# A change to a kernel

A Trainium2 kernel in raw Bass. Each change is traced through the code before it is run; then its result is given, and at the end why.

## The inputs

From the reference program:

~~~python
D_MODEL = 1024
BATCH = 1
SEQ = 256
DEPTH = 2
DEC_BATCH = 8
DEC_SEQ = 16
PAST_LEN = 512
CHUNK = 64
QBLK = 128
N_MIXERS = 2
N_MLA = (DEPTH + 1) // 2
N_RET = DEPTH // 2
MLA_HEADS = D_MODEL // 128
QK_NOPE = 128
QK_ROPE = 64
V_HEAD = 128
Q_LORA = 3 * D_MODEL // 8
KV_LORA = D_MODEL // 4
MLA_SCALE = (QK_NOPE + QK_ROPE) ** -0.5
RET_HEADS = 4
RET_DK = D_MODEL // RET_HEADS
RET_DV = 2 * D_MODEL // RET_HEADS
FFN_DIM = 256 * ((8 * D_MODEL // 3 + 255) // 256)
EPS = 1e-6
ROPE_THETA = 10000.0
kernel_name = 'mla_retention_macaron_stream_step'
_drawn_inputs = setup_inputs
def setup_inputs(seed: int = 0) -> dict:
    key = jax.random.key(seed)
    ks = iter(jax.random.split(key, 40))
    D, F = D_MODEL, FFN_DIM
    def nrm(shape, scale=1.0):
        return jax.random.normal(next(ks), shape, jnp.float32) * scale
    def gain(shape):
        return 1.0 + 0.01 * jax.random.normal(next(ks), shape, jnp.float32)
    return {
        'x_prompt': nrm((BATCH, SEQ, D)),
        'x_sample': nrm((DEC_BATCH, DEC_SEQ, D)),
        'cache_ckv': nrm((N_MLA, DEC_BATCH, PAST_LEN, KV_LORA)),
        'cache_kpe': nrm((N_MLA, DEC_BATCH, PAST_LEN, QK_ROPE)),
        'state_ret': nrm((N_RET, DEC_BATCH, RET_HEADS, RET_DK, RET_DV)),
        'norm_ffn1': gain((DEPTH, D)),
        'w_ffn1_gate': nrm((DEPTH, D, F), D ** -0.5),
        'w_ffn1_up': nrm((DEPTH, D, F), D ** -0.5),
        'w_ffn1_down': nrm((DEPTH, F, D), F ** -0.5),
        'norm_mix': gain((DEPTH, D)),
        'w_dq': nrm((N_MLA, D, Q_LORA), D ** -0.5),
        'q_norm': gain((N_MLA, Q_LORA)),
        'w_uq': nrm((N_MLA, Q_LORA, MLA_HEADS * (QK_NOPE + QK_ROPE)), Q_LORA ** -0.5),
        'w_dkv': nrm((N_MLA, D, KV_LORA + QK_ROPE), D ** -0.5),
        'kv_norm': gain((N_MLA, KV_LORA)),
        'w_uk': nrm((N_MLA, KV_LORA, MLA_HEADS, QK_NOPE), KV_LORA ** -0.5),
        'w_uv': nrm((N_MLA, KV_LORA, MLA_HEADS, V_HEAD), KV_LORA ** -0.5),
        'w_o_mla': nrm((N_MLA, MLA_HEADS * V_HEAD, D), (MLA_HEADS * V_HEAD) ** -0.5),
        'w_ret_in': nrm((N_RET, D, 2 * RET_HEADS * RET_DK + 2 * RET_HEADS * RET_DV), D ** -0.5),
        'ret_gn': gain((N_RET, RET_HEADS * RET_DV)),
        'w_ret_out': nrm((N_RET, RET_HEADS * RET_DV, D), (RET_HEADS * RET_DV) ** -0.5),
        'norm_ffn2': gain((DEPTH, D)),
        'w_ffn2_gate': nrm((DEPTH, D, F), D ** -0.5),
        'w_ffn2_up': nrm((DEPTH, D, F), D ** -0.5),
        'w_ffn2_down': nrm((DEPTH, F, D), F ** -0.5),
        'norm_final': gain((D,)),
    }
def setup_inputs(seed=0):
    import zlib
    import numpy as np
    out = dict(_drawn_inputs(seed))
    spreads = {}
    factors = {'norm_ffn1': 6.905,
     'norm_mix': 3.635,
     'q_norm': 8.0,
     'kv_norm': 5.83,
     'ret_gn': 64.0,
     'norm_ffn2': 21.911,
     'norm_final': 31.365}
    for name, (base, spread) in spreads.items():
        noise = np.random.default_rng([zlib.crc32(name.encode()), seed]).standard_normal(out[name].shape)
        drawn = base * np.exp(spread * noise) if base else spread * noise
        out[name] = jnp.asarray(drawn.astype(out[name].dtype))
    for name, factor in factors.items():
        out[name] = (out[name] * factor).astype(out[name].dtype)
    return out
~~~

## The kernel

This version passes the check below. Parts that the changes do not touch are left out, as marked.

~~~python
import math
from contextlib import ExitStack
import concourse.bass as bass
import numpy as np
from concourse import mybir
from concourse.alu_op_type import AluOpType as ALU
F32 = mybir.dt.float32
F32R = mybir.dt.float32r
ACT = mybir.ActivationFunctionType
AX = mybir.AxisListType
P = 128
D_MODEL, SEQ, DEPTH, DEC_BATCH, DEC_SEQ, PAST_LEN = 1024, 256, 2, 8, 16, 512
CHUNK, QBLK = 64, 128
MLA_HEADS, NOPE, ROPE, Q_LORA, KV_LORA = D_MODEL // 128, 128, 64, 3 * D_MODEL // 8, D_MODEL // 4
MLA_SCALE = (NOPE + ROPE) ** -0.5
RET_HEADS = 4
RET_DK, RET_DV = D_MODEL // RET_HEADS, 2 * D_MODEL // RET_HEADS
FFN_DIM = 256 * ((8 * D_MODEL // 3 + 255) // 256)
EPS = 1e-6
ROPE_THETA = 10000.0
T = SEQ + DEC_BATCH * DEC_SEQ
TT = T // P
KD = D_MODEL // P
KF = FFN_DIM // P
KQ = Q_LORA // P
KV = KV_LORA // P
# ... lines 27 to 33 left out
KV_GAIN = Q_GAIN + KQ
RET_GAIN = KV_GAIN + KV
NG = RET_GAIN + RET_HEADS * RET_DV // P
N_NORMS = 3 * DEPTH + 1
STORES = 3 * TT
def stream_kernel(nc, a, out):
    ctx = ExitStack()
    with ctx:
        def sb(name, shape, dt=F32, where=ctx):
            return where.enter_context(nc.sbuf_tensor(name, shape, dt))
# ... lines 44 to 49 left out
        def sem(name):
            if name not in sems:
                sems[name] = ctx.enter_context(nc.semaphore(name))
            return sems[name]
        X = sb("X", [P, KD, T])
        XH = sb("XH", [P, KD, T], F32R)
        XL = sb("XL", [P, KD, T], F32R)
        RAW = sb("RAW", [P, 2, SLOT])
        WH = sb("WH", [P, 2, SLOT], F32R)
        WL = sb("WL", [P, 2, SLOT], F32R)
        gains = sb("gains", [P, NG])
        ident = sb("ident", [P, P])
        ones = sb("ones", [P, P])
        rsb = sb("rsb", [P, T + TT])
# ... lines 64 to 67 left out
        bank = [ctx.enter_context(nc.psum_tensor(f"bank{i}", [P, 512], F32)) for i in range(8)]
        gate_ps, up_ps, down_ps, norm_ps, misc_ps = bank[0:2], bank[2:4], bank[4:6], bank[6], bank[7]
# ... lines 70 to 72 left out
            gs = sb("gs", [P, 2, T], F32, r)
# ... lines 74 to 82 left out
        hi_done, lo_done, multiplied = sem("hi_done"), sem("lo_done"), sem("multiplied")
# ... lines 84 to 108 left out
        def product(pe, ps, w, k, xh, xl, first, last):
            wh, wl = w(WH, k), w(WL, k)
            pe.matmul(ps, wh, xh, start=first, stop=False)
            pe.matmul(ps, wh, xl, start=False, stop=False)
            return pe.matmul(ps, wl, xh, start=False, stop=last)
# ... lines 114 to 196 left out
                self.gate_done, self.scaled = sem("gate_done"), sem("gate_scaled")
# ... lines 198 to 200 left out
            def slot(self, c):
                return c % 2
# ... lines 203 to 356 left out
                sp.dma_start(dst, ytok[:, t, :]).then_inc(sem("stored"), 16)
# ... lines 358 to 404 left out
        class Mla:
# ... lines 406 to 409 left out
            def look_act(self, act, q):
                c = self.c0 + q + 2
                if self.widths[q + 2]:
                    split_hi(act, c, c % 2, c // 2, self.widths[q + 2])
            def look_dve(self, dve, q):
                if self.widths[q + 2]:
                    split_lo(dve, self.c0 + q + 2, (self.c0 + q) % 2, self.widths[q + 2])
# ... lines 417 to 450 left out
                                sp.dma_start(dst, tok[:, t, lo:hi]).then_inc(sem("stored"), 16)
# ... lines 452 to 584 left out
                def turn(h):
                    pe.wait_ge(sem("m_pr"), 2 * (h + 1))
                    if h < 2:
                        pe.wait_ge(sem("m_tok"), TT)
                    if h >= 2:
                        pe.wait_ge(sem("m_prT"), h - 1)
                    for i in range(SC // P):
                        mm = pe.transpose(down_ps[h % 2][:, i * P:(i + 1) * P], pr[:, h % 2, i * P:(i + 1) * P], ident[:, :])
                    mm.then_inc(sem("m_prTurned"), 1)
# ... lines 594 to 655 left out
                def turn(b):
                    pe.wait_ge(sem("m_ps"), b + 1)
                    if b == 0:
                        pe.wait_ge(sem("m_ol"), MLA_HEADS)
                    if b >= 1:
                        pe.wait_ge(sem("m_psT"), 2 * b)
                    for k in range(NC + 1):
                        ps = down_ps[1][:, k * P:(k + 1) * P] if k < NC else norm_ps[:, 0:P]
                        mm = pe.transpose(ps, ps_[:, b % 2, k * P:(k + 1) * P], ident[:, :])
                    mm.then_inc(sem("m_psTurned"), 1)
# ... lines 666 to 692 left out
            def act(self, act):
# ... lines 694 to 714 left out
                for i in range(MLA_HEADS + 3):
# ... lines 716 to 725 left out
                    if 0 <= h < MLA_HEADS:
# ... lines 727 to 730 left out
                        for blk in range(NP):
                            n = (blk + 1) * QBLK
                            act.activation(pr[:, h % 2, at:at + n], up_ps[h % 2][:, at:at + n], ACT.Exp,
                                           bias=stat[:, h % 2, 2 + blk:3 + blk], scale=MLA_SCALE,
                                           accum_out=stat[:, h % 2, 4 + blk:5 + blk]).then_inc(sem("m_exp"), 1)
# ... lines 736 to 748 left out
                for i in range(DEC_BATCH + 3):
# ... lines 750 to 757 left out
                    if 0 <= b < DEC_BATCH:
                        act.wait_ge(sem("m_snegmax"), b + 1)
                        act.wait_ge(sem("m_zero"), b + 1)
                        act.activation(ps_[:, b % 2, PAST], up_ps[1][:, :], ACT.Exp, bias=stat[:, b % 2, 2:3], scale=MLA_SCALE,
                                       accum_out=stat[:, b % 2, 4:5]).then_inc(sem("m_sexp"), 1)
                        at = PAST_LEN + b * DEC_SEQ
                        act.activation(ps_[:, b % 2, at:at + DEC_SEQ], down_ps[0][:, 0:DEC_SEQ], ACT.Exp,
                                       bias=stat[:, b % 2, 2:3], scale=MLA_SCALE,
                                       accum_out=stat[:, b % 2, 5:6]).then_inc(sem("m_sexp"), 1)
# ... lines 767 to 779 left out
                act.wait_ge(sem("stored"), 16 * 2 * TT)
# ... lines 781 to 784 left out
            def dve(self, dve):
                c0 = self.c0
# ... lines 787 to 819 left out
                for g in range(4):
                    q = 3 + g
                    for part in range(3):
                        dve.wait_ge(*((multiplied, c0 + q + 1) if part == 2 else (sem("m_part0"), 3 + 2 * g + part + 1)))
                        dst = qn[:, 2 * g + part, :] if part < 2 else pe_raw[:, :]
# ... lines 825 to 834 left out
                for i in range(MLA_HEADS + 3):
# ... lines 836 to 841 left out
                    if 0 <= h < MLA_HEADS:
                        dve.wait_ge(sem("m_scores"), h + 1)
                        at = 0
# ... lines 845 to 855 left out
                        at = 0
# ... lines 857 to 861 left out
                for i in range(DEC_BATCH + 3):
                    b = i
                    if b < DEC_BATCH:
# ... lines 865 to 867 left out
                        dve.tensor_copy(kt[0:ROPE, b % 2, KV, :], up_ps[0][0:ROPE, :]).then_inc(sem("m_kt_dve"), 1)
# ... lines 869 to 875 left out
                    if 0 <= b < DEC_BATCH:
                        st = stat[:, b % 2, :]
                        dve.wait_ge(sem("m_sscores"), b + 1)
                        dve.tensor_reduce(st[:, 0:1], up_ps[1][:, :], AX.X, ALU.max).then_inc(sem("m_smax"), 1)
                        dve.tensor_reduce(st[:, 1:2], down_ps[0][:, 0:DEC_SEQ], AX.X, ALU.max).then_inc(sem("m_smax"), 1)
                        dve.wait_ge(sem("m_smax"), 3 * b + 2)
                        dve.tensor_tensor(st[:, 3:4], st[:, 0:1], st[:, 1:2], ALU.max).then_inc(sem("m_smax"), 1)
                        dve.wait_ge(sem("m_smax"), 3 * b + 3)
                        dve.tensor_scalar(st[:, 2:3], st[:, 3:4], -MLA_SCALE, None, ALU.mult).then_inc(sem("m_snegmax"), 1)
                        dve.wait_ge(sem("m_sexp"), 2 * (b + 1))
                        dve.tensor_tensor(st[:, 6:7], st[:, 4:5], st[:, 5:6], ALU.add).then_inc(sem("m_sinv"), 1)
                        dve.wait_ge(sem("m_sinv"), 2 * b + 1)
                        dve.reciprocal(st[:, 7:8], st[:, 6:7]).then_inc(sem("m_sinv"), 1)
                        dve.wait_ge(sem("m_sinv"), 2 * b + 2)
                        dve.tensor_scalar(ps_[:, b % 2, :], ps_[:, b % 2, :], st[:, 7:8], None, ALU.mult).then_inc(sem("m_ps"), 1)
                for i in range(2):
                    dve.wait_ge(sem("m_oh"), MLA_HEADS + i + 1)
                    dve.tensor_tensor(XL[:, 4 * i:4 * i + 4, SEQ:T], down_ps[i][:, :].rearrange("p (h n) -> p h n", h=4),
                                      XH[:, 4 * i:4 * i + 4, SEQ:T].bitcast(F32), ALU.subtract).then_inc(sem("m_ol"), 1)
                for g in range(KD // 2):
                    for part in range(2):
                        m = 2 * g + part
                        dve.wait_ge(*((multiplied, c0 + 7 + g + 1) if part else (sem("m_o_part0"), g + 1)))
# ... lines 899 to 901 left out
                dve.wait_ge(sem("stored"), 16 * 2 * TT)
# ... lines 903 to 905 left out
            def pool(self, pool):
                pool.wait_ge(multiplied, self.c0)
# ... lines 908 to 911 left out
                for name, src, n, total, ready in (("q", cq, KQ, acc_q, 0), ("kv", ckv, KV, acc_kv, KQ)):
                    for t in range(n):
# ... lines 914 to 916 left out
                        dst = sq[:, 0, :] if t else total[:, :]
                        pool.tensor_tensor(dst, src[:, t, :], src[:, t, :], ALU.mult)\
                            .then_inc(sem(f"m_sq_{name}" if t else f"m_acc_{name}"), 1)
                        if t:
                            pool.wait_ge(sem(f"m_sq_{name}"), t)
                            pool.tensor_tensor(total[:, :], total[:, :], sq[:, 0, :], ALU.add).then_inc(sem(f"m_acc_{name}"), 1)
                pool.wait_ge(sem("m_rope"), 3 + 3 * 4)
                pool.tensor_copy(qps[:, :, :, :], qp[:, :, SEQ:T].rearrange("p h (b q) -> p b h q", b=DEC_BATCH))\
                    .then_inc(sem("m_qps"), 1)
                for b in range(DEC_BATCH):
                    if b == 0:
                        pool.wait_ge(sem("m_prT"), MLA_HEADS)
                        pool.wait_ge(sem("m_ol"), MLA_HEADS)
                    if b >= 2:
                        pool.wait_ge(sem("m_psTurned"), b - 1)
# ... lines 932 to 938 stand in the diff
        with ExitStack() as r:
            rtab = sb("rtab", [P, 2, T], F32, r)
            rturn = sb("rturn", [P, 2, T], F32, r)
            hc = sb("hc", [P, HC], F32, r)
            rot4 = sb("rot4", [P, 4, T], F32, r)
            qT = sb("qT", [P, D, T], F32, r)
            kT = sb("kT", [P, D, T], F32, r)
            kz = sb("kz", [P, 4, RET_DK], F32, r)
            vt = sb("vt", [P, TT, HV], F32, r)
# ... lines 948 to 956 stand in the diff
            zf = sb("zf", [P, 2, T], F32, r)
            zh = sb("zh", [P, E, T], F32R, r)
# ... lines 959 to 969 stand in the diff
            def look_dve(self, dve, h, q):
                split_lo(dve, self.c0 + q + 2 + self.PER * h, (self.c0 + q) % 2, SLOT)
            def sp(self, sp):
                win = a["w_ret_in"][0].rearrange("(k p) n -> p k n", p=P)
                wout = a["w_ret_out"][0].rearrange("(k p) n -> p k n", p=P)
                first, second = (0, KD * P), (KD * P, 2 * KD * P)
                k0, v0 = RET_HEADS * RET_DK, 2 * RET_HEADS * RET_DK
                g0 = v0 + RET_HEADS * HV
                def chunk(h, q, pieces):
# ... lines 979 to 997 stand in the diff
                    for j in range(2):
                        chunk(h, 4 + j, tiles(h * HV + (g0 + j * 2 * P)))
# ... lines 1000 to 1021 stand in the diff
            def pe(self, pe):
                pe.wait_ge(sem("xl"), KD * (self.s + 1))
                norm_sum_pe(pe, self.s)
                with pe.Fori(0, RET_HEADS) as h:
                    self.pe_head(pe, h)
            def pe_head(self, pe, h):
                c = self.c0 + self.PER * h
                def slot(q):
                    return (self.c0 + q) % 2
                def columns(q, banks, free=None):
                    pe.wait_ge(lo_done, c + (q + 1))
                    if free:
                        pe.wait_ge(*free)
                    for part, ps in enumerate(banks):
                        for k in range(KD):
                            mm = product(pe, ps[:, 0:T], lambda W, k: W[:, slot(q), (part * KD + k) * P:(part * KD + k + 1) * P],
                                         k, XH[:, k, :], XL[:, k, :], k == 0, k == KD - 1)
                        mm.then_inc(multiplied if part else sem("r_part"), 1)
                def values(q, banks, free=None):
                    pe.wait_ge(lo_done, c + (q + 1))
                    if free:
                        pe.wait_ge(*free)
                    for t, ps in enumerate(banks):
                        for k in range(KD):
                            wh, wl = WH[:, slot(q), k * 2 * P:(k + 1) * 2 * P], WL[:, slot(q), k * 2 * P:(k + 1) * 2 * P]
                            xh, xl = XH[:, k, t * P:(t + 1) * P], XL[:, k, t * P:(t + 1) * P]
                            pe.matmul(ps[:, 0:2 * P], xh, wh, start=(k == 0), stop=False)
# ... lines 1049 to 1170 stand in the diff
                    dve.wait_ge(self.stored[i], 16)
                    ins = dve.tensor_tensor(rturn[:, i, :], rtab[:, i, :], rsb[:, 0:T], ALU.mult)
                    ins.then_inc(sem("r_rturn"), 1)
                dve.wait_ge(sem("r_rturn"), 2)
                dve.tensor_copy(rst[:, 2, 3:4], ones[:, 0:1]).then_inc(self.x_done, 1)
                with dve.Fori(0, RET_HEADS) as h:
# ... lines 1177 to 1182 stand in the diff
                cos, sin = rturn[:, 0, :], rturn[:, 1, :]
                for i in range(2):
# ... lines 1185 to 1260 stand in the diff
                        pool.tensor_tensor(dst[:, 1, :], rot4[:, 1, :], rot4[:, 3, :], ALU.add).then_inc(sem("r_T"), 1)
                        if i == 0:
# ... lines 1263 to 1272 stand in the diff
        c_last = c_ret + Retention.PER * RET_HEADS
        whole, half = (SLOT, SLOT), (0, 0)
        phases = [Ffn(0, 0, 1, 0, 0, whole), Mla(1, c_mla, whole), Ffn(1, 0, 2, 2, c_mla + Mla.N_CHUNKS, whole),
                  Ffn(2, 1, 1, 3, c_mla + Mla.N_CHUNKS + C, whole), Retention(4, c_ret), Ffn(3, 1, 2, 5, c_last, half)]
        block = ctx.enter_context(nc.Block())
        @block.sync
# ... lines 1279 to 1286 stand in the diff
                if isinstance(ph, Retention):
                    ph.sp_end(sp)
            sp.wait_ge(sem("stored"), 16 * STORES)
        @block.gpsimd
        def _(pool):
            start_pool(pool)
            norm_sums_pool(pool, 0)
            for ph in phases:
# ... lines 1295 to 1313 left out
def constants():
# ... lines 1315 to 1320 left out
    turn, half = np.zeros((P, P), f), ROPE // 2
# ... lines 1322 to 1325 left out
    cos, sin = angles(ROPE)
    mla = np.concatenate([turn, np.tile(cos, (4, 1)), np.tile(sin, (4, 1))], axis=1)
    lg = np.log(f(1.0) - f(2.0) ** (-5.0 - np.arange(RET_HEADS, dtype=f))).astype(f).astype(np.float64)
    scale = RET_DK ** -0.5
# ... lines 1330 to 1364 left out
~~~

## The check

Each version is built for the chip and then run in the instruction-level simulator with its race detector on. The run must end, and the outputs must be finite and agree with the reference within bounds. A version can fail by a data race, a semaphore race, a deadlock, NaN or inf, wrong values, a read of memory that it has not written, or a refusal by the build. The simulator fills memory that was never written with NaN and refuses most reads of bytes that still belong to an earlier tile.

## Change 1, to the kernel above

~~~diff
--- before.py
+++ after.py
@@ -932,7 +932,9 @@
                     pool.memset(ps_[:, b % 2, NEW], 0.0).then_inc(sem("m_zero"), 1)
                 norm_sums_pool(pool, self.s + 1)
         HV, E, D = RET_DV, RET_DV // P, RET_DK // P
-        ST_SLOTS = 4
+        PAIR = 2 * DEC_SEQ
+        PAIRS = DEC_BATCH // 2
+        N_NEW = D * (DEC_BATCH + 1)
         HC = 4 * P + P + 8
         DECAY, XI, ZETA = slice(0, 4 * P), slice(4 * P, 5 * P), 5 * P
         G16 = ZETA + 4
@@ -948,9 +950,9 @@
             gt = sb("gt", [P, 2, T], F32, r)
             sg = sb("sg", [P, E, T], F32, r)
             at_ = sb("at_", [P, 4 * P], F32, r)
-            qz = sb("qz", [P, D, DEC_BATCH * (P + DEC_SEQ)], F32, r)
-            st = sb("st", [P, ST_SLOTS, D, HV], F32, r)
-            ns = sb("ns", [P, 2, D, HV], F32, r)
+            qz = sb("qz", [P, D, DEC_BATCH * PAIR], F32, r)
+            st = sb("st", [P, DEC_BATCH, D, HV], F32, r)
+            mark = sb("mark", [P, 5], F32, r)
             nsp = sb("nsp", [P, D, HV], F32, r)
             on = sb("on", [P, TT, HV], F32, r)
             rst = sb("rst", [P, 3, 4], F32, r)
@@ -959,11 +961,20 @@
             zl = sb("zl", [P, E, T], F32R, r)
         class Retention:
             PER = 8
-            STORES = (16 * (DEC_BATCH // 2 + 1), 16 * (DEC_BATCH // 2))
+            STORES = (16 * PAIRS, 16 * (PAIRS + 1))
             def __init__(self, s, c0):
                 self.s, self.c0 = s, c0
                 self.stored = (sem("r_stored0"), sem("r_stored1"))
+                self.st_in = (sem("r_st_in0"), sem("r_st_in1"))
                 self.x_base = 1 + KD * (RET_HEADS - 1)
+            Q_BANKS, K_BANKS = (bank[1], bank[7]), (bank[2], bank[3])
+            V_BANKS = ((bank[0], bank[4], bank[5]), (bank[6], bank[1], bank[7]))
+            TURNED_K, SCORES = (bank[2], bank[2], bank[3]), bank[4]
+            O_BANKS = (bank[5], bank[6], bank[7])
+            G_BANKS = (bank[0], bank[1], bank[0], bank[1])
+            NEW_BANKS = (bank[2:6] * 3) + [bank[2], bank[3], bank[4], bank[6], bank[7], bank[1]]
+            TURNED_O = (bank[6], bank[7], bank[0], bank[5])
+            OUT_BANKS = (bank[0], bank[5], bank[2], bank[3], bank[4], bank[6], bank[0], bank[5])
             def look_act(self, act, h, q):
                 c, s = self.c0 + q + 2, (self.c0 + q) % 2
                 split_hi(act, c + self.PER * h, s, c // 2 + self.PER // 2 * h, SLOT)
@@ -979,19 +990,9 @@
                     load(sp, self.c0 + q + self.PER * h, (self.c0 + q) % 2, pieces)
                 def tiles(col):
                     return [(first, win[:, :, bass.ds(col, P)]), (second, win[:, :, bass.ds(col + P, P)])]
-                def head_of(x, h):
-                    return x.rearrange("h (d p) e -> p (h d) e", p=P)[:, bass.ds(h * D, D), :]
-                def state(src, b):
-                    sp.dma_start(st[:, b % ST_SLOTS, :, :], src).then_inc(sem(f"r_st_in{b % ST_SLOTS}"), 16)
                 with sp.Fori(0, RET_HEADS) as h:
                     chunk(h, 0, tiles(h * RET_DK))
                     chunk(h, 1, tiles(h * RET_DK + k0))
-                    tables = a["c_ret"][:, bass.ds(h * HC, HC)]
-                    old = [head_of(a["state_ret"][0, b], h) for b in range(DEC_BATCH)]
-                    sp.wait_ge(self.x_done, KD * h + 1)
-                    sp.dma_start(hc[:, :], tables).then_inc(sem("r_hc_in"), 16)
-                    for b in range(ST_SLOTS):
-                        state(old[b], b)
                     for j in range(2):
                         w = win[:, :, bass.ds(h * HV + (v0 + j * 2 * P), 2 * P)]
                         chunk(h, 2 + j, [(first, w[:, 0:KD // 2, :]), (second, w[:, KD // 2:KD, :])])
@@ -1000,22 +1001,9 @@
                     for j in range(2):
                         w = wout[:, :, j * 4 * P:(j + 1) * 4 * P]
                         chunk(h, 6 + j, [(first, w[:, bass.ds(h * E, E // 2), :]), (second, w[:, bass.ds(h * E + E // 2, E // 2), :])])
-                    dst = head_of(out["new_state_prompt"][0, 0], h)
-                    new = [head_of(out["new_state_sample"][0, b], h) for b in range(DEC_BATCH)]
-                    sp.wait_ge(sem("r_ns"), 18 * h + 2)
-                    sp.dma_start(dst, nsp[:, :, :]).then_inc(self.stored[0], 16)
-                    for b in range(DEC_BATCH):
-                        sp.wait_ge(sem("r_ns"), 18 * h + (2 + 2 * (b + 1)))
-                        sp.dma_start(new[b], ns[:, b % 2, :, :]).then_inc(self.stored[b % 2], 16)
-                        if b + ST_SLOTS < DEC_BATCH:
-                            state(old[b + ST_SLOTS], b + ST_SLOTS)
             @property
             def x_done(self):
                 return sem(f"x_ready{self.s + 1}")
-            def sp_start(self, sp):
-                sp.wait_ge(multiplied, self.c0)
-                for i in range(2):
-                    sp.dma_start(rtab[:, i, :], a["c_rtab"][:, i * T:(i + 1) * T]).then_inc(self.stored[i], 16)
             def sp_end(self, sp):
                 for i in range(2):
                     sp.wait_ge(self.stored[i], self.STORES[i] * RET_HEADS + 16)
@@ -1049,122 +1037,158 @@
                             pe.matmul(ps[:, 0:2 * P], xh, wl, start=False, stop=False)
                             mm = pe.matmul(ps[:, 0:2 * P], xl, wh, start=False, stop=(k == KD - 1))
                         mm.then_inc(multiplied if t == TT - 1 else sem("r_part"), 1)
+                columns(0, self.Q_BANKS)
                 pe.wait_ge(self.x_done, KD * h + 1)
-                columns(0, (gate_ps[0], up_ps[0]))
-                columns(1, (gate_ps[1], up_ps[1]))
-                values(2, (down_ps[0], down_ps[1], norm_ps))
-                values(3, (gate_ps[0], up_ps[0], misc_ps), (sem("r_rot"), 8 * h + 4))
-                columns(4, (gate_ps[1], up_ps[1]), (sem("r_rot"), 8 * h + 8))
-                columns(5, (down_ps[0], down_ps[1]), (sem("r_v"), 6 * h + 3))
+                columns(1, self.K_BANKS)
+                values(2, self.V_BANKS[0])
+                values(3, self.V_BANKS[1], (sem("r_rot"), 8 * h + 4))
                 pe.wait_ge(sem("r_T"), 4 * h + 4)
-                pe.wait_ge(sem("r_v"), 6 * h + 6)
-                for t in range(TT):
-                    ps = (norm_ps, norm_ps, misc_ps)[t]
+                for t, ps in enumerate(self.TURNED_K):
                     for d in range(D):
                         at = (t % 2 * D + d) * P
                         mm = pe.transpose(ps[:, at:at + P], kT[:, d, t * P:(t + 1) * P], ident[:, :])
                 mm.then_inc(sem("r_k_turned"), 1)
+                pe.wait_ge(sem("r_v"), 6 * h + 2)
                 for at, ks, qs in ((0, slice(0, P), slice(0, SEQ)), (2 * P, slice(P, SEQ), slice(P, SEQ)),
                                    (3 * P, slice(SEQ, T), slice(SEQ, T))):
                     n = qs.stop - qs.start
                     for d in range(D):
-                        mm = pe.matmul(gate_ps[0][:, at:at + n], kT[:, d, ks], qT[:, d, qs], start=(d == 0), stop=(d == D - 1))
+                        mm = pe.matmul(self.SCORES[:, at:at + n], kT[:, d, ks], qT[:, d, qs], start=(d == 0), stop=(d == D - 1))
                 mm.then_inc(sem("r_scores"), 1)
+                o0, o1, os = self.O_BANKS
+                pe.wait_ge(sem("r_v"), 6 * h + 6)
+                pe.wait_ge(sem("r_qz"), D * h + D)
+                for odd in range(2):
+                    pe.wait_ge(self.st_in[odd], 16 * PAIRS * h + 16 * PAIRS)
+                    for d in range(D):
+                        for j in range(PAIRS):
+                            b = 2 * j + odd
+                            pe.matmul(os[j * PAIR:(j + 1) * PAIR, :], qz[:, d, b * PAIR:(b + 1) * PAIR], st[:, b, d, :],
+                                      start=(odd == 0 and d == 0), stop=False)
                 pe.wait_ge(sem("r_at"), h + 1)
-                pe.matmul(up_ps[0][:, :], at_[:, 0:P], vt[:, 0, :], start=True, stop=True)
-                pe.wait_ge(sem("r_gt"), 4 * h + 4)
-                pe.matmul(gate_ps[1][:, :], at_[:, P:2 * P], vt[:, 0, :], start=True, stop=False)
-                pe.matmul(gate_ps[1][:, :], at_[:, 2 * P:3 * P], vt[:, 1, :], start=False, stop=True).then_inc(sem("r_o"), 1)
-                ring = (norm_ps, misc_ps, down_ps[0])
-                pe.wait_ge(sem("r_kz"), 4 * h + 4)
+                pe.matmul(os[:, :], at_[:, 3 * P:4 * P], vt[:, 2, :], start=False, stop=True)
+                pe.matmul(o0[:, :], at_[:, 0:P], vt[:, 0, :], start=True, stop=True)
+                pe.matmul(o1[:, :], at_[:, P:2 * P], vt[:, 0, :], start=True, stop=False)
+                pe.matmul(o1[:, :], at_[:, 2 * P:3 * P], vt[:, 1, :], start=False, stop=True).then_inc(sem("r_o"), 1)
+                def new_states(part):
+                    odd, d = part // D, part % D
+                    if part == 0:
+                        pe.wait_ge(sem("r_kz"), 4 * h + 4)
+                        pe.wait_ge(sem("r_on"), TT * h + 1)
+                    for j in range(PAIRS):
+                        n = PAIRS * part + j
+                        if part:
+                            pe.wait_ge(sem("r_ns"), N_NEW * h + (n - PAIRS + 1))
+                        if part == 3 and j == 3:
+                            pe.wait_ge(sem("r_z"), E * h + 1)
+                        rows = slice(j * PAIR, (j + 1) * PAIR)
+                        pe.matmul(self.NEW_BANKS[n][:, :], kz[rows, 2 + odd, d * P:(d + 1) * P], vt[rows, 2, :],
+                                  start=True, stop=True).then_inc(sem("r_new"), 1)
+                def gate(n):
+                    q, part = 4 + n // 2, n % 2
+                    if part == 0:
+                        pe.wait_ge(lo_done, c + (q + 1))
+                    if n >= 2:
+                        pe.wait_ge(sem("r_gt"), E * h + (n - 1))
+                    for k in range(KD):
+                        mm = product(pe, self.G_BANKS[n][:, 0:T], lambda W, k: W[:, slot(q), (part * KD + k) * P:(part * KD + k + 1) * P],
+                                     k, XH[:, k, :], XL[:, k, :], k == 0, k == KD - 1)
+                    mm.then_inc(multiplied if part else sem("r_part"), 1)
+                def turn(e):
+                    for t in range(TT):
+                        mm = pe.transpose(self.TURNED_O[e][:, t * P:(t + 1) * P], on[:, t, e * P:(e + 1) * P], ident[:, :])
+                    mm.then_inc(sem("r_o_turned"), 1)
+                for n in range(3):
+                    gate(n)
+                    new_states(n)
+                pe.wait_ge(sem("r_on"), TT * h + TT)
+                turn(0)
+                turn(1)
+                gate(3)
+                pe.wait_ge(sem("r_gt"), E * h + 3)
+                turn(2)
+                pe.wait_ge(sem("r_ns"), N_NEW * h + 3 * PAIRS)
+                turn(3)
+                new_states(3)
                 for d in range(D):
+                    if d == 0:
+                        pe.wait_ge(sem("r_z"), E * h + 2)
+                    else:
+                        pe.wait_ge(sem("r_gt"), E * h + E)
                     for t in range(2):
-                        mm = pe.matmul(ring[d][:, :], kz[:, t, d * P:(d + 1) * P], vt[:, t, :], start=(t == 0), stop=(t == 1))
+                        mm = pe.matmul(self.NEW_BANKS[4 * PAIRS + d][:, :], kz[:, t, d * P:(d + 1) * P], vt[:, t, :],
+                                       start=(t == 0), stop=(t == 1))
                     mm.then_inc(sem("r_new"), 1)
-                so = down_ps[1]
-                pe.matmul(so[:, :], at_[:, 3 * P:4 * P], vt[:, 2, :], start=True, stop=False)
-                pe.wait_ge(sem("r_qz"), 2 * h + 2)
-                for b in range(DEC_BATCH):
-                    pe.wait_ge(sem(f"r_st_in{b % ST_SLOTS}"), 16 * (DEC_BATCH // ST_SLOTS) * h + 16 * (b // ST_SLOTS + 1))
-                    for d in range(D):
-                        mm = pe.matmul(so[:, :], qz[:, d, b * P:(b + 1) * P], st[:, b % ST_SLOTS, d, :], start=False,
-                                       stop=(b == DEC_BATCH - 1 and d == D - 1))
-                    if b == DEC_BATCH - 1:
-                        mm.then_inc(sem("r_o"), 1)
-                    rows = slice(b // 2 * 2 * DEC_SEQ, (b // 2 + 1) * 2 * DEC_SEQ)
-                    for d in range(D):
-                        j = 2 + 2 * b + d
-                        if j >= 3:
-                            pe.wait_ge(sem("r_ns"), 18 * h + (j - 2))
-                        pe.matmul(ring[j % 3][:, :], kz[rows, 2 + b % 2, d * P:(d + 1) * P], vt[rows, 2, :],
-                                  start=True, stop=True).then_inc(sem("r_new"), 1)
-                    if b == DEC_BATCH // 2:
-                        self.pe_turn(pe, h, (0, 1))
-                self.pe_turn(pe, h, (2,))
-                for q in (6, 7):
-                    pe.wait_ge(lo_done, c + (q + 1))
-                    banks = (norm_ps, misc_ps, down_ps[0], down_ps[1]) if q == 6 else (gate_ps[0], up_ps[0], gate_ps[1], up_ps[1])
-                    if q == 6:
-                        pe.wait_ge(sem("r_ns"), 18 * h + 18)
-                    for m, ps in enumerate(banks):
-                        for k in range(E):
-                            if q == 6 and m == 0:
-                                pe.wait_ge(sem("r_zl"), E * h + (k + 1))
-                            mm = product(pe, ps[:, 0:T], lambda W, k: W[:, slot(q), (4 * k + m) * P:(4 * k + m + 1) * P],
-                                         k, zh[:, k, :], zl[:, k, :], k == 0, k == E - 1)
-                        mm.then_inc(multiplied if m == 3 else sem("r_out"), 1)
-            def pe_turn(self, pe, h, ts):
-                pe.wait_ge(sem("r_on"), 3 * h + (ts[-1] + 1))
-                for e, ps in enumerate((gate_ps[0], up_ps[0], gate_ps[1], up_ps[1])):
-                    for t in ts:
-                        mm = pe.transpose(ps[:, t * P:(t + 1) * P], on[:, t, e * P:(e + 1) * P], ident[:, :])
-                    if ts[-1] == TT - 1:
-                        mm.then_inc(sem("r_o_turned"), 1)
+                for m, ps in enumerate(self.OUT_BANKS):
+                    q = 6 + m // 4
+                    if m % 4 == 0:
+                        pe.wait_ge(lo_done, c + (q + 1))
+                    if m == 0:
+                        pe.wait_ge(sem("r_z"), E * h + 3)
+                    if m == 2:
+                        pe.wait_ge(sem("r_ns"), N_NEW * h + N_NEW)
+                    if m >= 6:
+                        pe.wait_ge(self.x_done, KD * h + (m - 6 + 2))
+                    for k in range(E):
+                        if m == 0:
+                            pe.wait_ge(sem("r_zl"), E * h + (k + 1))
+                        mm = product(pe, ps[:, 0:T], lambda W, k: W[:, slot(q), (4 * k + m % 4) * P:(4 * k + m % 4 + 1) * P],
+                                     k, zh[:, k, :], zl[:, k, :], k == 0, k == E - 1)
+                    mm.then_inc(multiplied if m % 4 == 3 else sem("r_out"), 1)
             def act(self, act):
                 with act.Fori(0, RET_HEADS) as h:
                     self.act_head(act, h)
                 for m in range(KD):
                     norm_tile_act(act, self.s + 1, m, gain(KD * (self.s + 1) + m), self.x_base)
+                for i in range(2):
+                    act.wait_ge(self.stored[i], self.STORES[i] * RET_HEADS + 16)
                 norm_root_act(act, self.s + 1)
             def act_head(self, act, h):
                 c = self.c0 + self.PER * h
                 self.look_act(act, h, 0)
                 self.look_act(act, h, 1)
-                for j in range(2):
-                    for t, ps in enumerate((down_ps[0], down_ps[1], norm_ps) if j == 0 else (gate_ps[0], up_ps[0], misc_ps)):
+                def value_tiles(j):
+                    for t, ps in enumerate(self.V_BANKS[j]):
                         if t < TT - 1:
                             act.wait_ge(sem("r_part"), 8 * h + (2 + 2 * j + t + 1))
                         else:
                             act.wait_ge(multiplied, c + (2 + j + 1))
                         act.activation(vt[:, t, j * 2 * P:(j + 1) * 2 * P], ps[:, 0:2 * P], ACT.Copy,
                                        scale=rsb[:, T + t:T + t + 1]).then_inc(sem("r_v"), 1)
-                    self.look_act(act, h, 2 + j)
-                for e in range(E):
+                def silu(e):
                     act.wait_ge(sem("r_gt"), E * h + (e + 1))
                     act.activation(sg[:, e, :], gt[:, e % 2, :], ACT.Silu).then_inc(sem("r_sg"), 1)
-                    if e % 2:
-                        self.look_act(act, h, 4 + e // 2)
+                def z_hi(e):
+                    act.wait_ge(sem("r_z"), E * h + (e + 1))
+                    act.activation(zh[:, e, :], zf[:, e % 2, :], ACT.Copy).then_inc(sem("r_zh"), 1)
+                value_tiles(0)
+                self.look_act(act, h, 2)
+                value_tiles(1)
                 act.wait_ge(sem("r_hc_in"), 16 * h + 16)
                 act.wait_ge(sem("r_k_turned"), h + 1)
-                for i, src in enumerate((norm_ps[:, 0:RET_DK], norm_ps[:, RET_DK:2 * RET_DK], misc_ps[:, 0:RET_DK], misc_ps[:, 0:RET_DK])):
+                t0, t1, ts = (ps[:, at:at + RET_DK] for ps, at in zip(self.TURNED_K, (0, RET_DK, 0)))
+                for i, src in enumerate((t0, t1, ts, ts)):
                     act.activation(kz[:, i, :], src, ACT.Copy, scale=hc[:, ZETA + i:ZETA + i + 1]).then_inc(sem("r_kz"), 1)
-                def normalise(ts, o, v):
-                    banks = (up_ps[0], gate_ps[1], down_ps[1])
-                    act.wait_ge(sem("r_o"), 2 * h + o)
-                    for t in ts:
-                        act.activation(on[:, t, :], banks[t][:, :], ACT.Square, accum_out=rst[:, 0, t:t + 1]).then_inc(sem("r_sq"), 1)
-                    act.wait_ge(sem("r_var"), 4 * h + v)
-                    act.activation(rst[:, 2, ts[0]:ts[-1] + 1], rst[:, 1, ts[0]:ts[-1] + 1], ACT.Sqrt).then_inc(sem("r_root"), 1)
-                    act.wait_ge(sem("r_root"), 2 * h + o)
-                    for t in ts:
-                        act.activation(on[:, t, :], banks[t][:, :], ACT.Copy, scale=rst[:, 2, t:t + 1]).then_inc(sem("r_on"), 1)
-                normalise((0, 1), 1, 2)
-                normalise((2,), 2, 4)
-                for e in range(E):
-                    act.wait_ge(sem("r_z"), E * h + (e + 1))
-                    act.activation(zh[:, e, :], zf[:, e % 2, :], ACT.Copy).then_inc(sem("r_zh"), 1)
-                self.look_act(act, h, 6)
-                self.look_act(act, h, 7)
+                self.look_act(act, h, 3)
+                act.wait_ge(sem("r_o"), h + 1)
+                for t in range(TT):
+                    act.activation(on[:, t, :], self.O_BANKS[t][:, :], ACT.Square, accum_out=rst[:, 0, t:t + 1]).then_inc(sem("r_sq"), 1)
+                act.wait_ge(sem("r_var"), 2 * h + 2)
+                act.activation(rst[:, 2, 0:TT], rst[:, 1, 0:TT], ACT.Sqrt).then_inc(sem("r_root"), 1)
+                act.wait_ge(sem("r_root"), h + 1)
+                for t in range(TT):
+                    act.activation(on[:, t, :], self.O_BANKS[t][:, :], ACT.Copy, scale=rst[:, 2, t:t + 1]).then_inc(sem("r_on"), 1)
+                silu(0)
+                silu(1)
+                self.look_act(act, h, 4)
+                silu(2)
+                z_hi(0)
+                z_hi(1)
+                silu(3)
+                z_hi(2)
+                z_hi(3)
+                for q in (5, 6, 7):
+                    self.look_act(act, h, q)
             def dve(self, dve):
                 dve.wait_ge(sem("rs"), self.s + 1)
                 for i in range(2):
@@ -1177,6 +1201,8 @@
                     self.dve_head(dve, h)
                 for m in range(KD):
                     norm_tile_dve(dve, self.s + 1, m, gain(KD * (self.s + 1) + m))
+                for i in range(2):
+                    dve.wait_ge(self.stored[i], self.STORES[i] * RET_HEADS + 16)
                 norm_root_dve(dve, self.s + 1)
             def dve_head(self, dve, h):
                 c = self.c0 + self.PER * h
@@ -1185,76 +1211,95 @@
                     dve.wait_ge(sem("r_part"), 8 * h + (i + 1))
                     if i:
                         dve.wait_ge(sem("r_T"), 4 * h + 2)
-                    dve.tensor_tensor(rot4[:, 0, :], gate_ps[i][:, 0:T], cos, ALU.mult).then_inc(sem("r_rot"), 1)
-                    dve.tensor_tensor(rot4[:, 1, :], gate_ps[i][:, 0:T], sin, ALU.mult).then_inc(sem("r_rot"), 1)
+                    x1, x2 = (self.Q_BANKS, self.K_BANKS)[i]
+                    dve.tensor_tensor(rot4[:, 0, :], x1[:, 0:T], cos, ALU.mult).then_inc(sem("r_rot"), 1)
+                    dve.tensor_tensor(rot4[:, 1, :], x1[:, 0:T], sin, ALU.mult).then_inc(sem("r_rot"), 1)
                     dve.wait_ge(multiplied, c + (i + 1))
-                    dve.tensor_tensor(rot4[:, 2, :], up_ps[i][:, 0:T], sin, ALU.mult).then_inc(sem("r_rot"), 1)
-                    dve.tensor_tensor(rot4[:, 3, :], up_ps[i][:, 0:T], cos, ALU.mult).then_inc(sem("r_rot"), 1)
+                    dve.tensor_tensor(rot4[:, 2, :], x2[:, 0:T], sin, ALU.mult).then_inc(sem("r_rot"), 1)
+                    dve.tensor_tensor(rot4[:, 3, :], x2[:, 0:T], cos, ALU.mult).then_inc(sem("r_rot"), 1)
                     self.look_dve(dve, h, i)
                 self.look_dve(dve, h, 2)
+                dve.wait_ge(sem("r_hc_in"), 16 * h + 16)
+                dve.wait_ge(sem("r_scores"), h + 1)
+                dve.tensor_tensor(at_[:, :], self.SCORES[:, :], hc[:, DECAY], ALU.mult).then_inc(sem("r_at"), 1)
                 self.look_dve(dve, h, 3)
-                for e in range(E):
+                dve.wait_ge(sem("r_sq"), TT * h + TT)
+                dve.tensor_scalar(rst[:, 1, 0:TT], rst[:, 0, 0:TT], 1.0 / HV, EPS, ALU.mult, ALU.add).then_inc(sem("r_var"), 1)
+                dve.wait_ge(sem("r_var"), 2 * h + 1)
+                dve.reciprocal(rst[:, 1, 0:TT], rst[:, 1, 0:TT]).then_inc(sem("r_var"), 1)
+                def gate(e):
                     if e % 2:
                         dve.wait_ge(multiplied, c + (4 + e // 2 + 1))
                     else:
                         dve.wait_ge(sem("r_part"), 8 * h + (6 + e // 2 + 1))
                     if e >= 2:
                         dve.wait_ge(sem("r_sg"), E * h + (e - 1))
-                    ps = (gate_ps[1], up_ps[1], down_ps[0], down_ps[1])[e]
-                    dve.tensor_tensor(gt[:, e % 2, :], ps[:, 0:T], rsb[:, 0:T], ALU.mult).then_inc(sem("r_gt"), 1)
-                    if e % 2:
-                        self.look_dve(dve, h, 4 + e // 2)
-                dve.wait_ge(sem("r_hc_in"), 16 * h + 16)
-                dve.wait_ge(sem("r_scores"), h + 1)
-                dve.tensor_tensor(at_[:, :], gate_ps[0][:, :], hc[:, DECAY], ALU.mult).then_inc(sem("r_at"), 1)
-                def variance(t0, t1, v):
-                    dve.wait_ge(sem("r_sq"), 3 * h + t1)
-                    dve.tensor_scalar(rst[:, 1, t0:t1], rst[:, 0, t0:t1], 1.0 / HV, EPS, ALU.mult, ALU.add).then_inc(sem("r_var"), 1)
-                    dve.wait_ge(sem("r_var"), 4 * h + v)
-                    dve.reciprocal(rst[:, 1, t0:t1], rst[:, 1, t0:t1]).then_inc(sem("r_var"), 1)
-                variance(0, 2, 1)
-                ring = (norm_ps, misc_ps, down_ps[0])
-                for j in range(18):
-                    dve.wait_ge(sem("r_new"), 18 * h + (j + 1))
-                    if j < 2:
-                        if j == 0:
-                            dve.wait_ge(self.stored[0], self.STORES[0] * h + 16)
-                        dve.tensor_copy(nsp[:, j, :], ring[j][:, :]).then_inc(sem("r_ns"), 1)
-                        continue
-                    b, d = j // 2 - 1, j % 2
-                    if b >= 1 and d == 0:
-                        dve.wait_ge(self.stored[b % 2], self.STORES[b % 2] * h + 16 * (b // 2 + (2, 1)[b % 2]))
-                    dve.scalar_tensor_tensor(ns[:, b % 2, d, :], st[:, b % ST_SLOTS, d, :], hc[:, G16:G16 + 1], ring[j % 3][:, :],
-                                             ALU.mult, ALU.add).then_inc(sem("r_ns"), 1)
-                variance(2, 3, 3)
-                for e in range(E):
+                    dve.tensor_tensor(gt[:, e % 2, :], self.G_BANKS[e][:, 0:T], rsb[:, 0:T], ALU.mult).then_inc(sem("r_gt"), 1)
+                def new_states(part):
+                    odd, d = part // D, part % D
+                    for j in range(PAIRS):
+                        n = PAIRS * part + j
+                        dve.wait_ge(sem("r_new"), N_NEW * h + (n + 1))
+                        old = st[:, 2 * j + odd, d, :]
+                        dve.scalar_tensor_tensor(old, old, hc[:, G16:G16 + 1], self.NEW_BANKS[n][:, :],
+                                                 ALU.mult, ALU.add).then_inc(sem("r_ns"), 1)
+                def z(e):
                     dve.wait_ge(sem("r_o_turned"), E * h + (e + 1))
+                    dve.wait_ge(sem("r_sg"), E * h + (e + 1))
                     if e >= 2:
                         dve.wait_ge(sem("r_zl"), E * h + (e - 1))
-                    ps = (gate_ps[0], up_ps[0], gate_ps[1], up_ps[1])[e]
-                    dve.scalar_tensor_tensor(zf[:, e % 2, :], ps[:, 0:T], gains[:, bass.ds(E * h + (RET_GAIN + e), 1)], sg[:, e, :],
-                                             ALU.mult, ALU.mult).then_inc(sem("r_z"), 1)
-                    if e >= 1:
-                        self.dve_zl(dve, h, e - 1)
-                self.dve_zl(dve, h, E - 1)
-                for q in (6, 7):
-                    banks = (norm_ps, misc_ps, down_ps[0], down_ps[1]) if q == 6 else (gate_ps[0], up_ps[0], gate_ps[1], up_ps[1])
-                    for m, ps in enumerate(banks):
-                        if m < 3:
-                            dve.wait_ge(sem("r_out"), 6 * h + (3 * (q - 6) + m + 1))
-                        else:
-                            dve.wait_ge(multiplied, c + (q + 1))
-                        mm = 4 * (q - 6) + m
-                        dve.tensor_tensor(X[:, mm, :], X[:, mm, :], ps[:, 0:T], ALU.add).then_inc(self.x_done, 1)
-                    self.look_dve(dve, h, q)
+                    dve.scalar_tensor_tensor(zf[:, e % 2, :], self.TURNED_O[e][:, 0:T], gains[:, bass.ds(E * h + (RET_GAIN + e), 1)],
+                                             sg[:, e, :], ALU.mult, ALU.mult).then_inc(sem("r_z"), 1)
+                for e in range(2):
+                    gate(e)
+                    new_states(e)
+                self.look_dve(dve, h, 4)
+                gate(2)
+                new_states(2)
+                z(0)
+                z(1)
+                self.dve_zl(dve, h, 0)
+                self.dve_zl(dve, h, 1)
+                gate(3)
+                z(2)
+                z(3)
+                self.dve_zl(dve, h, 2)
+                self.dve_zl(dve, h, 3)
+                new_states(3)
+                dve.wait_ge(self.stored[1], self.STORES[1] * h + 16)
+                for d in range(D):
+                    n = 4 * PAIRS + d
+                    dve.wait_ge(sem("r_new"), N_NEW * h + (n + 1))
+                    dve.tensor_copy(nsp[:, d, :], self.NEW_BANKS[n][:, :]).then_inc(sem("r_ns"), 1)
+                self.look_dve(dve, h, 5)
+                for m, ps in enumerate(self.OUT_BANKS):
+                    if m % 4 < 3:
+                        dve.wait_ge(sem("r_out"), 6 * h + (3 * (m // 4) + m % 4 + 1))
+                    else:
+                        dve.wait_ge(multiplied, c + (6 + m // 4 + 1))
+                    dve.tensor_tensor(X[:, m, :], X[:, m, :], ps[:, 0:T], ALU.add).then_inc(self.x_done, 1)
+                    if m % 4 == 3:
+                        self.look_dve(dve, h, 6 + m // 4)
             def dve_zl(self, dve, h, e):
                 dve.wait_ge(sem("r_zh"), E * h + (e + 1))
                 dve.tensor_tensor(zl[:, e, :], zf[:, e % 2, :], zh[:, e, :].bitcast(F32), ALU.subtract).then_inc(sem("r_zl"), 1)
             def pool(self, pool):
                 pool.wait_ge(multiplied, self.c0)
+                for i in range(2):
+                    pool.dma_start(rtab[:, i, :], a["c_rtab"][:, i * T:(i + 1) * T]).then_inc(self.stored[i], 16)
                 pool.memset(qz[:, :, :], 0.0).then_inc(sem("r_zero"), 1)
                 pool.wait_ge(sem("r_zero"), 1)
+                def head_of(x, h):
+                    return x.rearrange("h (d p) e -> p (h d) e", p=P)[:, bass.ds(h * D, D), :]
+                def wait_at_mark(i, count, value):
+                    pool.wait_ge(count, value)
+                    pool.tensor_tensor(mark[:, i:i + 1], ones[:, 0:1], ones[:, 0:1], ALU.mult).then_inc(sem("r_mark"), 1)
                 with pool.Fori(0, RET_HEADS) as h:
+                    pool.dma_start(hc[:, :], a["c_ret"][:, bass.ds(h * HC, HC)]).then_inc(sem("r_hc_in"), 16)
+                    for odd in range(2):
+                        wait_at_mark(odd, self.stored[odd], self.STORES[odd] * h + 16)
+                        for b in range(odd, DEC_BATCH, 2):
+                            pool.dma_start(st[:, b, :, :], head_of(a["state_ret"][0, b], h)).then_inc(self.st_in[odd], 16)
                     for i, dst in enumerate((qT, kT)):
                         pool.wait_ge(sem("r_rot"), 8 * h + (4 * i + 4))
                         pool.tensor_tensor(dst[:, 0, :], rot4[:, 0, :], rot4[:, 2, :], ALU.subtract).then_inc(sem("r_T"), 1)
@@ -1263,10 +1308,17 @@
                             pool.wait_ge(sem("r_hc_in"), 16 * h + 16)
                             pool.wait_ge(sem("r_T"), 4 * h + 2)
                             for d in range(D):
-                                pool.tensor_tensor(qz[:, d, :].rearrange("p (b n) -> p b n", n=P + DEC_SEQ)[:, :, 0:DEC_SEQ],
-                                                   qT[:, d, SEQ:T].rearrange("p (b n) -> p b n", n=DEC_SEQ),
-                                                   hc[:, XI].rearrange("p (b n) -> p b n", n=DEC_SEQ), ALU.mult)\
-                                    .then_inc(sem("r_qz"), 1)
+                                def runs(x, n):
+                                    return x.rearrange("p (j e n) -> p j e n", e=n, n=DEC_SEQ)
+                                pool.tensor_tensor(runs(qz[:, d, :], 4)[:, :, 0:4:3, :], runs(qT[:, d, SEQ:T], 2),
+                                                   runs(hc[:, XI], 2), ALU.mult).then_inc(sem("r_qz"), 1)
+                    for odd in range(2):
+                        wait_at_mark(2 + odd, sem("r_ns"), N_NEW * h + 2 * PAIRS * (odd + 1))
+                        for b in range(odd, DEC_BATCH, 2):
+                            pool.dma_start(head_of(out["new_state_sample"][0, b], h), st[:, b, :, :])\
+                                .then_inc(self.stored[odd], 16)
+                    wait_at_mark(4, sem("r_ns"), N_NEW * h + N_NEW)
+                    pool.dma_start(head_of(out["new_state_prompt"][0, 0], h), nsp[:, :, :]).then_inc(self.stored[1], 16)
                 norm_sums_pool(pool, self.s + 1, self.x_base)
         C = 2 * KD + KF
         c_mla, c_ret = C, 3 * C + Mla.N_CHUNKS
@@ -1279,8 +1331,6 @@
         def _(sp):
             start_sp(sp)
             for ph in phases:
-                if isinstance(ph, Retention):
-                    ph.sp_start(sp)
                 ph.sp(sp)
             end_sp(sp)
             for ph in phases:
~~~

### Trace

1. Hunks in order.
 - Constants: `ST_SLOTS` goes; `PAIR`=32, `PAIRS`=4, `N_NEW`=18 come.
 - Buffers: `qz` [P,2,256], `st` with 8 slots, `ns` dropped, `mark` [P,5] added.
 - Class: `STORES`=(64,80), `st_in` semaphores, bank tables.
 - `sp`: table, state and new-state DMAs and `sp_start` go; Pool issues them.
 - `pe_head`: `columns(0)` precedes the `x_done` wait; the order of scores, outputs, gates, new states, turns and output products is new.
 - `act`, `dve`: reordered, with `stored` waits before `norm_root`.
 - `pool`: rtab, hc, st loads, compact `qz`, in-place state stores with `mark` ops.

2. Space. `qz` goes 9216 to 2048 bytes, `st` 16384 to 32768, `ns` removes 8192, `mark` adds 20: about +1 KiB per partition. The visible global and retention buffers come near 192,000 bytes against about 208 KiB usable; unseen globals prevent a total, and growth is small.

3. Is `qz` laid out correctly? `runs(qz[:, d, :], 4)` is 4 pairs × 4 × 16, and `0:4:3` picks e=0 and e=3. For j=0, b=0 uses columns 0:32 with data in 0:16; b=1 uses 32:64 with data in 48:64. Output rows 0:16 get b=0, rows 16:32 get b=1, zeros elsewhere from the memset, which is awaited by `r_zero`. j=3 ends at 256. `qT` and XI as (4,2,16) match. Pool reads and writes only SBUF here.

4. Accumulation in `os` = bank 7. Each j writes partitions 32j:32j+32, start=True only at odd=0, d=0. The Trainium skill's PSUM page says a first matmul clears bits for the bank over the quadrants it writes, so the four starts do not disturb each other. The full-height `at_` matmul then has start=False and adds everywhere. All have K=128, so no differing row tiles share the bank. The sum is complete before `r_o`.

5. `NEW_BANKS` by n: 0..11 are 2,3,4,5 three times; 12..15 are 2,3,4,6; 16 is 7; 17 is 1. First trip: bank 2,3 turned keys are read before `r_kz` 4h+4; bank 4 scores before `r_at`; bank 5 (o0) before `r_on` 3h+1. n=4 waits r_ns 18h+1, n=11 waits 18h+8: each the previous user's read. n=12 waits 9; n=15 waits r_ns 12 plus `r_z` 1, freeing bank 6. n=16 waits `r_z` 2 (bank 7), n=17 waits `r_gt` 4 (bank 1).

6. Gates and turns. gate(0) in bank 0 follows `r_v` 6h+6; gate(2) reuses it after r_gt 1; gate(3) reuses bank 1 after r_gt 2. turn(0), turn(1) use banks 6,7 after r_on 3h+3. turn(2) uses bank 0 after r_gt 3. turn(3) uses bank 5 after r_ns 12. Each wait covers the last reader.

7. Output banks 0,5,2,3,4,6,0,5. m=0 waits `r_z` 3 for bank 0. Bank 5 at m=1 needs z(3) read, yet no wait names r_z 4. m=0 at k=3 waits `r_zl` 4, and `dve_zl(3)` waits r_zh 4, which waits r_z 4; that closes it. m=2 waits r_ns 18. m=6 waits x_done 8h+2, the initial 1 plus 8h plus the m=0 add; m=7 waits 8h+3.

8. Head start. For h≥1, `columns(0)` writes banks 1,7, last read by the `nsp` copies; r_ns 18h+18 was awaited at m=2. K banks 2,3 and V banks 0,4,5 follow x_done 8h+1, all adds of the prior head. V1 banks 6,1,7 follow r_rot 8h+4. Scores in bank 4 wait r_v 6h+2, exactly the t=1 read; O banks wait 6h+6.

9. At h=0, does `columns(0)` now race with `norm_root`? PE has waited for `xl` but not yet for x_done 1, which implied `rs`. Banks written are 1 and 7, not `norm_ps` (bank 6). Whether a norm reads `misc_ps` stands in left-out lines. `rsb` is [P, T+TT] = 387 columns, which fit one bank, but this stays unproved.

10. Deadlock, DVE against PE and ACT. DVE: look 2, at_ (needs scores), look 3, variance, gate0/new0, gate1/new1, look 4. PE gate(0) needs chunk 4 low half, look 2: earlier. gate(2) needs look 3: earlier, and ACT's look 3 follows only kz. ACT look 4 needs multiplied c+5, given by gate(1), and silu(1). Then DVE gate2, new2, z0, z1, zl0 (needs z_hi(0), after silu(2), after r_gt 3: given). gate3 then z2, z3; silu(3) needs r_gt 4: given. PE turn(3) needs r_ns 12: before. new3 follows on both. Output chunk 7 needs look 5, before the add loop. No cycle.

11. Counts. `r_part` is 2 from columns, 4 from values, 2 from gates: 8 a head; DVE waits 8h+7 and 8h+8. `r_out` 6, `r_var` 2, `r_o` 1, `r_root` 1 agree with their waits. The r_ns marks are 18h+8 (parts 0,1, even samples), 18h+16, 18h+18.

12. Pool DMAs. stored[0] gets 16 + 64h, stored[1] 16 + 80h; head h waits exactly those full totals before reloading `st`. st_in waits 64h+64, all four loads of that parity, so no partial increments of a later DMA fill it. DVE's stored[1] ≥ 80h+16 before `nsp` is already ordered through Pool's mark, st_in and r_new, so this head's stores cannot be what meets it.

13. `hc` is loaded at the loop top with no x_done wait. Does a reader of head h remain? Pool has passed r_ns 18h+18. DVE's DECAY and G16 reads precede it; kz reads precede via r_kz and r_new; Pool's XI read via r_qz. Closed.

14. In-place states: `old` is output and in0 identically, with one PSUM input, legal on VectorE. PE read `st` for `os` earlier in order, before r_new. At h=0 the loads follow multiplied ≥ c0 and rtab's landing; any leftover reader of an aliased Ffn buffer is in unseen lines.

15. Other carry-over. `vt`, `kz`, `on`, `at_`, `kT` rewrites depend on PE products of head h+1, after head h's reads. `gt` slots 0,1 are covered by z(2), z(3) waiting r_sg 3,4; `zf` by r_zl after r_zh. `mark` is rewritten only by Pool and never read; later Pool self-waits on `r_T` stand between repeats. After the last head ACT and DVE wait stored 272 and 336, equal to 16+256 and 16+320, before `norm_root`, which protects `st` and `nsp` from the next Ffn.

16. Weighing: no fault follows from the printed lines. The riskiest new access is `columns(0)` into bank 7 before x_done at h=0; for later heads r_ns 18h+18 closes it, and for the first head only the choice of banks away from `norm_ps` supports it. An unseen norm use of `misc_ps` would give a data race. Next is bank 5 at m=1, closed by `r_zl` at m=0. The forecast is a pass.

Verdict before the run: it passes the check (chance of passing: 78 in 100).

### Result

The version passed the check.

## Why change 1 passed

A near version failed with a data race:

~~~text
RaceCondition: Single-core race (core 0)
WRITE(gs) without proper synchronization with prior op READ(st) that updates r_stored1 to 304, but this WRITE only waited on r_stored1 >= 256. The prior op is SDMA packets on SWDGE queue 0 (qPoolDynamic) engines 0,1,2,3,4,5,6,7,8,9,10,11,12,13,14,15 (#71 on engine 0).
[cut]
~~~

From that version to this one (the hunks that bear on the fault; 3 others are left out):

~~~diff
--- before.py
+++ after.py
@@ -1140,4 +1141,6 @@
                 for m in range(KD):
                     norm_tile_act(act, self.s + 1, m, gain(KD * (self.s + 1) + m), self.x_base)
+                for i in range(2):
+                    act.wait_ge(self.stored[i], self.STORES[i] * RET_HEADS + 16)
                 norm_root_act(act, self.s + 1)
             def act_head(self, act, h):
@@ -1199,4 +1202,6 @@
                 for m in range(KD):
                     norm_tile_dve(dve, self.s + 1, m, gain(KD * (self.s + 1) + m))
+                for i in range(2):
+                    dve.wait_ge(self.stored[i], self.STORES[i] * RET_HEADS + 16)
                 norm_root_dve(dve, self.s + 1)
             def dve_head(self, dve, h):
~~~

The weakest place is the hand-over from `st` to the next `Ffn`. `st` is now both the state buffer and the source of Pool-issued stores, and its bytes are reused after retention. Per head `STORES` adds 64 to `r_stored0` and 80 to `r_stored1`, over a base of 16, so the last totals are 272 and 336.

The near version's message names READ(st), whose update takes `r_stored1` to 304, against WRITE(gs), which had waited only for 256. The value 256 is 16 + 80·3, the count needed before the last head reloads `st`. That head's odd stores then give 272, 288, 304 and 320, and the prompt store gives 336. So the read is the third odd store, which that wait does not order before `gs` overwrites its source.

This version puts `act.wait_ge(self.stored[i], self.STORES[i] * RET_HEADS + 16)` and the same `dve` wait before `norm_root_act` and `norm_root_dve`. Both engines therefore hold full totals before their `Ffn` streams. Which of them writes `gs` is in left-out lines; the pair of waits covers either. The deciding rule, from the DMA skill page and matched by the message, is that a count short of its full completion count does not show a DMA finished.

On a chip. No chip run of this version is shown, and a pass in the simulator leaves that open.

The trace in hindsight. The forecast was right. Step 15 decided it: it computed 272 and 336 and named the waits before `norm_root` as what protects `st` and `nsp` from the next `Ffn`. Step 16 ranked bank 7 in `columns(0)` at the first head as the riskiest access, while the near run broke at the hand-over to `gs`. Steps 9 and 14 left doubts on unseen lines, the norm's use of `misc_ps` and earlier readers under `st`; the pass settles both for the simulator only. The space total of step 2 was partial, and the build accepted it.

To carry over. When a change makes a long-lived buffer the source of DMA stores and its bytes are reused by a later phase, check that every engine writing there is first ordered after the completion of the last iteration's stores, as here by a wait for their full count, and not only after the count that guarded the last reload.
